# A change to a kernel

A Trainium2 kernel in raw Bass. Each change is traced through the code before it is run; then its result is given, and at the end why.

## The inputs

From the reference program:

~~~python
D_MODEL = 1024
BATCH = 1
SEQ = 512
DEPTH = 2
DEC_BATCH = 1
DEC_SEQ = 256
PAST_LEN = 128
N_MIXERS = 2
N_A = (DEPTH + 1) // 2
N_B = DEPTH // 2
CHUNK = 64
EPS = 1e-6
MLSTM_HEADS = 4
MLSTM_QK = D_MODEL // 2
MLSTM_V = D_MODEL
MLSTM_DK = MLSTM_QK // MLSTM_HEADS
MLSTM_DV = MLSTM_V // MLSTM_HEADS
MLSTM_IN = 2 * MLSTM_QK + 2 * MLSTM_V + 4 * MLSTM_HEADS
M_INIT = -1e30
GLA_HEADS = 4
GLA_K = D_MODEL // 2
GLA_V = D_MODEL
GLA_DK = GLA_K // GLA_HEADS
GLA_DV = GLA_V // GLA_HEADS
GLA_RANK = 16
GLA_TAU = 16.0
GLA_IN = 2 * GLA_K + 2 * GLA_V + 2 * GLA_RANK
D_FF = ((8 * D_MODEL // 3 + 255) // 256) * 256
kernel_name = "bidir_mlstm_gla_hybrid_encoder"
_drawn_inputs = setup_inputs
def setup_inputs(seed: int = 0) -> dict:
    key = jax.random.key(seed)
    ks = jax.random.split(key, 20)
    f32 = jnp.float32
    nrm = lambda k, s, sc: jax.random.normal(k, s, f32) * sc
    gate_offset = jnp.repeat(jnp.array([0.0, 3.0, 0.0, 3.0], f32), MLSTM_HEADS)
    return {
        "x_prompt": nrm(ks[0], (BATCH, SEQ, D_MODEL), 1.0),
        "x_sample": nrm(ks[1], (DEC_BATCH, DEC_SEQ, D_MODEL), 1.0),
        "norm_mix_g": 1.0 + nrm(ks[2], (DEPTH, D_MODEL), 0.02),
        "norm_ffn_g": 1.0 + nrm(ks[3], (DEPTH, D_MODEL), 0.02),
        "norm_final_g": 1.0 + nrm(ks[4], (D_MODEL,), 0.02),
        "mlstm_w_in": nrm(ks[5], (N_A, D_MODEL, MLSTM_IN), D_MODEL ** -0.5),
        "mlstm_b_gate": gate_offset + nrm(ks[6], (N_A, 4 * MLSTM_HEADS), 0.1),
        "mlstm_head_g": 1.0 + nrm(ks[7], (N_A, MLSTM_V), 0.02),
        "mlstm_w_out": nrm(ks[8], (N_A, MLSTM_V, D_MODEL), MLSTM_V ** -0.5),
        "gla_w_in": nrm(ks[9], (N_B, D_MODEL, GLA_IN), D_MODEL ** -0.5),
        "gla_w_a2": nrm(ks[10], (N_B, 2, GLA_RANK, GLA_K), GLA_RANK ** -0.5),
        "gla_b_a": nrm(ks[11], (N_B, 2, GLA_K), 0.1),
        "gla_head_g": 1.0 + nrm(ks[12], (N_B, GLA_V), 0.02),
        "gla_w_out": nrm(ks[13], (N_B, GLA_V, D_MODEL), GLA_V ** -0.5),
        "ffn_w_gu": nrm(ks[14], (DEPTH, D_MODEL, 2 * D_FF), D_MODEL ** -0.5),
        "ffn_w_down": nrm(ks[15], (DEPTH, D_FF, D_MODEL), D_FF ** -0.5),
    }
def setup_inputs(seed=0):
    import zlib
    import numpy as np
    out = dict(_drawn_inputs(seed))
    spreads = {}
    factors = {'norm_ffn_g': 2.774,
     'norm_final_g': 2.872,
     'mlstm_head_g': 3.997,
     'gla_b_a': 2.954,
     'gla_head_g': 6.312}
    for name, (base, spread) in spreads.items():
        noise = np.random.default_rng([zlib.crc32(name.encode()), seed]).standard_normal(out[name].shape)
        drawn = base * np.exp(spread * noise) if base else spread * noise
        out[name] = __import__('jax').numpy.asarray(drawn.astype(out[name].dtype))
    for name, factor in factors.items():
        out[name] = (out[name] * factor).astype(out[name].dtype)
    return out
~~~

## The kernel

This version passes the check below. Parts that the changes do not touch are left out, as marked.

~~~python
from contextlib import ExitStack
import concourse.bass as bass
from concourse import mybir
F32 = mybir.dt.float32
F32R = mybir.dt.float32r
ALU = mybir.AluOpType
ACT = mybir.ActivationFunctionType
P = 128
SEQS = (512, 256)
T = sum(SEQS)
HT = T // 2
TT = T // P
# ... lines 13 to 25 left out
BLOCKS = (2, 4, 4, 4, 4, 4)
PAIRS = 8 + sum(BLOCKS) // 2 + 2 * len(BLOCKS)
PQ, PK, PVAL, PO, POUT = 0, 1, 2, 4, 6
PGU = tuple(8 + sum(BLOCKS[:b]) // 2 + 2 * b for b in range(len(BLOCKS)))
PDN = tuple(p + nb // 2 for p, nb in zip(PGU, BLOCKS))
FFP = sum(BLOCKS) // 2
FAST = tuple(sum(BLOCKS[:b]) // 2 - 1 for b in range(len(BLOCKS)))
# ... lines 33 to 41 left out
FIRST_T = (0, 0, 0, 0, 4, 4)
LAST_T = (3, 3, 3, 3, 5, 5)
# ... lines 44 to 70 left out
def build(nc, x_prompt, x_sample, norm_mix_g, norm_ffn_g, norm_final_g,
# ... lines 72 to 78 left out
    with ExitStack() as ctx:
# ... lines 80 to 112 left out
        with ExitStack() as r:
            s_tmp = sb("s_tmp", [P, 2, 4, P], F32, r)
# ... lines 115 to 180 left out
        def w_block(s, r, kk):
            return raw[s][:, 4 * kk:4 * kk + 4, r * P:(r + 1) * P]
        def unit(w, j):
            return w[j // 4][:, 2 * (j % 4):2 * (j % 4) + 2, :].rearrange("p a (b n) -> p (a b) n", b=2)
        def w_source(s, j):
            return (w_block(s, 0, 0), s_tmp[:, 1, :, :], s_tmp[:, 0, :, :], w_block(s, 0, 1),
                    w_block(s, 1, 0), w_block(s, 1, 1), w_block(s, 0, 0))[j]
# ... lines 188 to 207 left out
        raw_loaded = [sem(f"raw_loaded{s}") for s in range(2)]
# ... lines 209 to 220 left out
        ss_done, ln_done, rstd_done = sem("ss_done"), sem("ln_done"), sem("rstd_done")
# ... lines 222 to 245 left out
        op_sum, op_hi, op_lo, p_done = sem("op_sum"), sem("op_hi"), sem("op_lo"), sem("p_done")
# ... lines 247 to 251 left out
        def _(sp):
# ... lines 253 to 258 left out
            def load_w(q, s, src, wait=True):
                if wait:
                    sp.wait_ge(w_lo_ready, 2 * q + s - 1)
                sp.dma_start(raw[s][:, 0:src.shape[1], :], src).then_inc(raw_loaded[s], 16)
            sp.dma_start(raw[0][:, 0:4, :], w_in[0][:, 0:4, 0:W]).then_inc(first_raw, 16)
            sp.dma_start(raw[0][:, 4:8, :], w_in[0][:, 4:8, 0:W]).then_inc(raw_loaded[0], 16)
# ... lines 265 to 281 left out
            def load_gate(L, h):
                n = 2 * (PAIRS * L + PO) + h
                sp.wait_ge(w_lo_ready, n if h else n - 1)
                sp.dma_start(raw[0][:, :, :], w_in[L][:, :, (2 * PO + h) * W:(2 * PO + h + 1) * W]
                             ).then_inc(raw_loaded[h % 2], 16)
            def load_out(L, s, src):
                sp.dma_start(raw[s][:, :, :], src).then_inc(raw_loaded[s], 16)
            for L in range(2):
# ... lines 290 to 322 left out
                for b, nb in enumerate(BLOCKS):
                    c0 = sum(BLOCKS[:b])
                    with sp.Fori(0, nb // 2) as i:
                        for s in range(2):
                            load_w(i + q0 + PGU[b], s, w_gu[L][:, :, bass.ds(i * W + (s * DFF + c0 * P), W)])
# ... lines 328 to 344 left out
        def _(pe):
            def mm(out, lhsT, rhs, start, stop):
                return nc.tensor.matmul(out, lhsT, rhs, start=start, stop=stop)
            def side_by_side(groups, parts, half, kdim, before=None, k_from=0, k_end=True):
                r_hi, r_lo = parts
                lasts = []
                for k in range(k_from, kdim):
                    if before is not None:
# ... lines 353 to 382 left out
            def sum_squares(e, half):
                pe.wait_ge(sq_acc, 16 * e - 2 + 2 * half)
                mm(bank[3 * half][:, 0:HT], ones[:, :], sq_sum[:, half, :], True, True).then_inc(ss_done, 1)
# ... lines 386 to 389 left out
            def fast_tile(q, s, sp, L=None):
# ... lines 391 to 403 left out
                pe.wait_ge(op_lo, 6 * u + 1)
                product(0, 0, *h_parts(0, 0)).then_inc(p_done, 1)
                if L is not None:
                    pe.wait_ge(t_lo, 2 * L + 1)
                pe.wait_ge(op_lo, 6 * u + 2)
                product(1, 1, *t_parts(2)).then_inc(p_done, 1)
                if L is not None:
                    pe.wait_ge(t_low_pool, 2 * L + 2)
                pe.wait_ge(op_lo, 6 * u + 3)
                product(2, 2, *t_parts(3)).then_inc(p_done, 1)
                pe.wait_ge(op_lo, 6 * u + 4)
                product(3, 3, *h_parts(1, 0)).then_inc(p_done, 1)
                if L is not None:
                    pe.wait_ge(t_lo, 2 * L + 2)
                pe.wait_ge(op_lo, 6 * u + 5)
                pe.wait_ge(c_read, 6 * u + 1)
                product(4, 0, *t_parts(1)).then_inc(p_done, 1)
                pe.wait_ge(op_lo, 6 * u + 6)
# ... lines 422 to 438 left out
            def input_sum(half):
                pe.wait_ge(x_diag, 3 * (half + 1))
                pe.wait_ge(vec_ready, half + 1)
                mm(bank[7][:, 0:HT], ones[:, :], sq_sum[:, half, :], True, True).then_inc(ss_done, 1)
# ... lines 443 to 515 left out
            def mlstm(q0):
                fill = gate_filler(q0)
                def scores(h, tiles):
# ... lines 519 to 524 left out
                    for j in tiles:
                        first, last_t = FIRST_T[j] * P, (LAST_T[j] + 1) * P
                        out = bank[j][:, :] if j < 4 else bank[5][:, (j - 4) * 256:(j - 3) * 256]
                        mm(out, k_of[h][:, j * P:(j + 1) * P], q_of[h][:, first:last_t], True, True
# ... lines 529 to 723 left out
            for L in range(2):
# ... lines 725 to 818 left out
                for b, nb in enumerate(BLOCKS):
                    n_pairs = nb // 2
                    start = 0
                    if b == 0:
                        q = q0 + PGU[0]
# ... lines 824 to 838 left out
                    if b == 1:
                        for s in range(2):
                            fast_tile(q0 + PGU[1], s, 10 * L, L)
                        start = 1
                    for i in range(start, n_pairs):
                        for s in range(2):
                            fast_tile(i + q0 + PGU[b], s, i + (10 * L + FAST[b]))
                    f0 = 4 * (FFP * L + sum(BLOCKS[:b]) // 2) + 4
# ... lines 847 to 852 left out
                    if b + 1 < len(BLOCKS):
# ... lines 854 to 891 left out
        def _(act):
            def split(q, s, wait=True, nb=KC):
                act.wait_ge(raw_loaded[s], 16 * (q + 1))
# ... lines 895 to 897 left out
            def split_gate(L, h):
                n = PAIRS * L + PO
                act.wait_ge(raw_loaded[h % 2], 16 * (n + h // 2 + 1))
# ... lines 901 to 911 left out
            def high(s, out, src=None):
                act.wait_ge(ht_ready, s + 1)
                nc.scalar.copy(out, ht[:, s % 4, :] if src is None else src).then_inc(hi_ready, 1)
            def fast_high(q, s, u, j, after_plain=False):
                if j == 0:
                    act.wait_ge(raw_loaded[s], 16 * (q + 1))
# ... lines 918 to 923 left out
                if j == 1:
                    act.wait_ge(op_sum, 4 * u + 3)
                if j == 6:
                    act.wait_ge(op_sum, 4 * u + 4)
# ... lines 928 to 931 left out
            def fast_pair(q, sp, nb, b, i):
                for s in range(2):
                    u = 2 * sp + s
                    nq, ns = (q, 1) if s == 0 else (q + 1, 0)
                    plain = nb is not None and s == 1
# ... lines 937 to 940 left out
                    if not plain:
                        fast_high(nq, ns, u + 1, 0)
                        fast_high(nq, ns, u + 1, 1)
                        fast_high(nq, ns, u + 1, 2)
# ... lines 945 to 950 left out
                    else:
                        fast_high(nq, ns, u + 1, 3)
                    if s == 1:
                        a_high(0, at_done, 4 * sp + 1, b, i)
                    if not plain:
                        fast_high(nq, ns, u + 1, 4)
# ... lines 957 to 961 left out
                    if not plain:
                        fast_high(nq, ns, u + 1, 5)
# ... lines 964 to 968 left out
                    if not plain:
                        fast_high(nq, ns, u + 1, 6)
# ... lines 971 to 982 left out
            def first_pair(L, q):
# ... lines 984 to 993 left out
                split(q + 1, 0, nb=BLOCKS[0])
# ... lines 995 to 998 left out
                split(q + 1, 1, nb=BLOCKS[0])
# ... lines 1000 to 1009 left out
            def norm_rstd(e, half):
                act.wait_ge(ss_done, 2 * e + half + 1)
# ... lines 1012 to 1019 left out
            def squares(q, e, ns):
                for n in ns:
# ... lines 1022 to 1025 left out
                    if c == 0:
                        act.wait_ge(ss_done, 2 * (e - 1) + g // 2 + 1)
# ... lines 1028 to 1044 left out
            def take(q, s, g, b=None):
                act.wait_ge(mm_done[s], 4 * q + (g + 1))
                return bank[4 * s + g if b is None else b][:, 0:HT]
# ... lines 1048 to 1259 left out
            act.wait_ge(raw_loaded[0], 16)
# ... lines 1261 to 1268 left out
            for L in range(2):
# ... lines 1270 to 1306 left out
                split(q0 + PVAL + 1, 1)
                if L == 1:
                    exponentials(0, 0)
                    softplus(0, 1, ht[:, 2:4, :])
                take_values(1, 0)
                split_gate(L, 0)
                if L == 1:
                    exponentials(0, 1)
                    softplus(1, 0, qe[:, 1, 0, :])
                take_values(1, 1)
                (gla if L else mlstm)()
                split(q0 + POUT + 1, 0)
                split(q0 + POUT + 1, 1)
                split(q0 + PGU[0], 0)
                norm(2 * L + 1, q0 + PGU[0])
                for b, nb in enumerate(BLOCKS):
                    n_pairs = nb // 2
                    if b == 0:
                        first_pair(L, q0 + PGU[0])
                    for i in range(1 if b == 0 else 0, n_pairs):
                        fast_pair(i + q0 + PGU[b], i + 10 * L + FAST[b], nb if i == n_pairs - 1 else None,
                                  b, i)
                    if L == 0 and b == 0:
                        act.wait_ge(gate_w_loaded, 32)
                        act.wait_ge(gw_zero, 2)
                        src = gate_raw[:, :, :].rearrange("p k (b r) -> p k b r", b=1)
                        dst = g_hi[:, :, :].rearrange("p k (b r) -> p k b r", b=4)[:, :, 0:3, :]
                        nc.scalar.copy(dst, src.to_broadcast([P, KC, 3, 2 * RANK])).then_inc(gw_hi, 1)
                    if L == 0 and b == 1:
                        act.wait_ge(a2_loaded, 16 * 6)
                        act.wait_ge(gw_lo, 3)
                        nc.scalar.copy(w_a2[:, :, :], w_a2_raw[:, :, :]).then_inc(a2_split, 1)
                    if b + 1 < len(BLOCKS):
                        for s in range(2):
                            split(q0 + PDN[b] + 1, s, nb=nb)
                        if b == 0:
                            first_operands(L, q0 + PGU[1])
                        for j in range(7 if b else 0):
                            fast_high(q0 + PGU[b + 1], 0, 2 * (10 * L + FAST[b + 1]), j, True)
                    else:
                        q = q0 + PDN[b]
                        log_exp_table()
                        squares(q, 2 * L + 2, range(0, 4))
                        split(q + 1, 0, nb=nb)
                        squares(q, 2 * L + 2, range(4, 8))
                        split(q + 1, 1, nb=nb)
                        squares(q, 2 * L + 2, range(8, 12))
                        if L == 0:
                            split(PAIRS, 0)
                        squares(q, 2 * L + 2, range(12, 15))
                if L == 0:
                    norm(2, PAIRS)
            def token_rms(half):
                ts = slice(3 * half, 3 * half + 3)
                act.wait_ge(tok_sum, half + 1)
                nc.scalar.activation(rms[:, 0, ts], bank[0 if half == 0 else 5][:, ts], ACT.Sqrt,
                                     bias=eps_col[:, 0:1], scale=1.0 / D).then_inc(rms_done, 1)
            nc.scalar.preload_act_table(ACT.Sqrt)
            act.wait_ge(sq_acc, 63)
            token_rms(0)
            act.wait_ge(taken[1], 8 * PAIRS)
            nc.scalar.activation(sq_new[:, :], xT[:, KC - 1, halves[1]], ACT.Square).then_inc(last_sq, 1)
            for t in range(TT):
                if t == 2:
                    token_rms(1)
                act.wait_ge(rms_inv, t // 3 + 1)
                act.wait_ge(fin_t, 2 * t + 1)
                nc.scalar.mul(y_tok[:, t, 0:512], bank[1 + 2 * t % 4][:, :], rms[:, 1, t:t + 1]
                              ).then_inc(fin_copied[0], 1)
        @block.vector
        def _(dve):
            V = nc.vector
            def split(q, s, nb=KC):
                dve.wait_ge(w_hi_ready, 2 * q + s + 1)
                V.tensor_tensor(w_lo[s][:, 0:nb, :], raw[s][:, 0:nb, :], w_hi[s][:, 0:nb, :].bitcast(F32),
                                ALU.subtract).then_inc(w_lo_ready, 1)
            def split_gate(L, h):
                dve.wait_ge(w_hi_ready, 2 * (PAIRS * L + PO) + h + 1)
                V.tensor_tensor(w_lo[0][:, :, :], raw[0][:, :, :], w_hi[0][:, :, :].bitcast(F32),
                                ALU.subtract).then_inc(w_lo_ready, 1)
# ... lines 1387 to 1404 stand in the diff
                else:
# ... lines 1406 to 1416 stand in the diff
                hi, lo = [a_part(part, 2 * i + g % 2, b)[:, halves[g // 2]] for part in range(2)]
                V.tensor_tensor(lo, at[:, g, :], hi.bitcast(F32), ALU.subtract).then_inc(a_ready, 1)
            def fast_pair(q, sp, f, nb, b, i):
                for s in range(2):
                    u = 2 * sp + s
                    nq, ns = (q, 1) if s == 0 else (q + 1, 0)
                    plain = nb is not None and s == 1
                    dst = at if s else sg
                    p1, v, u1, u2 = u_tmp[:, 0, :], u_tmp[:, 1, :], rstd[:, 0, :], rstd[:, 1, :]
                    out = [bank[4 * s + b][:, 0:HT] for b in range(4)]
                    def times(n, g):
# ... lines 1428 to 1434 stand in the diff
                    if u:
                        dve.wait_ge(taken[1 - s], 4 * q + 4 * s)
                    V.tensor_tensor(u1, p1, out[1], ALU.add).then_inc(c_read, 1)
                    if not plain:
                        fast_low(nq, ns, u + 1, 1)
                    dve.wait_ge(p_done, 6 * u + 3)
                    dve.wait_ge(c_read, 6 * u + 1)
                    V.tensor_tensor(u2, u1, out[2], ALU.add).then_inc(c_read, 1)
                    if not plain:
                        fast_low(nq, ns, u + 1, 2)
                    dve.wait_ge(p_done, 6 * u + 4)
                    if s == 0:
                        dve.wait_ge(taken[1], 4 * q)
                        if sp:
                            dve.wait_ge(at_done, 4 * sp)
                    else:
                        dve.wait_ge(a_ready, 4 * f + 4)
                    V.tensor_tensor(dst[:, 0, :], p1, out[3], ALU.add).then_inc(c_read, 1)
                    if not plain:
                        fast_low(nq, ns, u + 1, 3)
                    if s == 1:
                        dve.wait_ge(c_read, 6 * u + 3)
                        times(1, 0)
                    if plain:
                        split(q + 1, 0, nb)
                    dve.wait_ge(p_done, 6 * u + 5)
                    dve.wait_ge(c_read, 6 * u + 2)
                    V.tensor_tensor(v, u1, out[0], ALU.add).then_inc(c_read, 1)
                    V.tensor_tensor(dst[:, 3, :], u2, out[0], ALU.add).then_inc(c_read, 1)
                    if not plain:
                        fast_low(nq, ns, u + 1, 4)
                    if s == 1:
                        dve.wait_ge(c_read, 6 * u + 5)
                        times(2, 3)
                        a_low(f, 1, 0, b, i)
                    dve.wait_ge(p_done, 6 * u + 6)
                    V.tensor_tensor(dst[:, 1, :], u2, out[1], ALU.subtract).then_inc(c_read, 1)
                    if not plain:
                        fast_low(nq, ns, u + 1, 5)
                    if s == 1:
                        dve.wait_ge(c_read, 6 * u + 6)
                        times(3, 1)
                        a_low(f, 2, 3, b, i)
                        if plain:
                            a_low(f, 3, 1, b, i)
                    dve.wait_ge(mm_done[s], 4 * q + 4)
                    dve.wait_ge(c_read, 6 * u + 4)
                    V.tensor_tensor(dst[:, 2, :], v, out[2], ALU.add).then_inc(taken[s], 4)
                    if not plain:
                        fast_low(nq, ns, u + 1, 6)
                    if s == 1:
                        dve.wait_ge(taken[1], 4 * q + 4)
                        times(4, 2)
                        if not plain:
                            a_low(f, 3, 1, b, i)
                        a_low(f, 4, 2, b, i)
                    if plain:
                        split(q + 1, 1, nb)
            def t_low(L, n, i):
                dve.wait_ge(t_hi, 4 * L + i)
                hi, lo = [p.rearrange("p (h c) t -> p h c t", h=2) for p in t_parts(n)]
                V.tensor_tensor(lo, t_source(n), hi.bitcast(F32), ALU.subtract).then_inc(t_lo, 1)
            def first_pair(L, q, f, e):
                def times(g):
                    dve.wait_ge(mm_done[1], 4 * q + (g + 1))
                    dve.wait_ge(taken[0], 4 * q + (g + 1))
                    dve.wait_ge(a_ready, 4 * f + 4)
                    V.tensor_tensor(at[:, g, :], sg[:, g, :], bank[4 + g][:, 0:HT], ALU.mult).then_inc(taken[1], 1)
                times(0)
                times(1)
                dve.wait_ge(lo_ready, NORM_S[e] + 16)
                b11, b12, b21, b22 = h_block(0, 0), h_block(0, 1), h_block(1, 0), h_block(1, 1)
                V.tensor_tensor(b11, b12, b11, ALU.subtract).then_inc(t_sum, 1)
                dve.wait_ge(t_sum, 4 * L + 1)
                V.tensor_tensor(b12, b22, b12, ALU.subtract).then_inc(t_sum, 1)
                dve.wait_ge(t_sum, 4 * L + 2)
                V.tensor_tensor(b22, b22, b11, ALU.subtract).then_inc(t_sum, 1)
                dve.wait_ge(t_sum, 4 * L + 3)
                V.tensor_tensor(b21, b22, b21, ALU.subtract).then_inc(t_sum, 1)
                split(q + 1, 0, BLOCKS[0])
# ... lines 1515 to 1521 left out
                split(q + 1, 1, BLOCKS[0])
            def norm_both(e, half, k0, k1):
                def low(c):
# ... lines 1525 to 1527 left out
                    V.tensor_tensor(h_lo[:, c, halves[half]], src, h_hi[:, c, halves[half]].bitcast(F32),
                                    ALU.subtract).then_inc(lo_ready, 1)
# ... lines 1530 to 1535 left out
            def last_square(e, n):
                dve.wait_ge(group_sq, GROUP_SQ[e] + (n - 12 if e % 2 else n - 1))
                dve.wait_ge(sq_acc, 16 * (e - 1) + n)
                V.tensor_tensor(sq_sum[:, n // 14, :], sq_sum[:, n // 14, :], sg[:, n % 4, :], ALU.add
# ... lines 1540 to 1552 left out
            def add_residual(q, s, g, c):
# ... lines 1554 to 1561 left out
                V.tensor_tensor(x, x, src, ALU.add).then_inc(taken[s], 1)
# ... lines 1563 to 1571 left out
            def mlstm():
                row = (lambda d, h: 32 * d + h)
                def weights(h, k, piece):
# ... lines 1575 to 1579 left out
                    first = FIRST_T[j] * P
                    src = bank[j][:, t0 - first:t0 - first + w] if j < 4 else \
                        bank[5][:, (j - 4) * 256 + t0 - first:(j - 4) * 256 + t0 - first + w]
# ... lines 1583 to 1600 left out
                def finish(n):
# ... lines 1602 to 1609 left out
                    else:
                        dve.wait_ge(fin_done, 12 * (n // 12) + OUTS.index((0, t)) + 1)
                        V.scalar_tensor_tensor(out=out, in0=b[:, 0:DV], scalar=dn[:, 1:2], in1=out,
                                               op0=ALU.mult, op1=ALU.add).then_inc(fin_done, 1)
# ... lines 1614 to 1647 left out
            def logits(h, d, banks, out):
                for half in range(2):
                    dve.wait_ge(z_ready, 4 * h + 2 * d + half + 1)
                    V.tensor_scalar(out[half], bank[banks[half]][:, 0:HT],
                                    b_a[:, 4 * d + h:4 * d + h + 1], None, ALU.add).then_inc(z_taken, 1)
# ... lines 1653 to 1656 left out
            def log_gates(h, d, z, soft, sums):
                dve.wait_ge(z_ln, 2 * h + d + 1)
                V.scalar_tensor_tensor(out=soft, in0=z, scalar=0.0, in1=soft, op0=ALU.min, op1=ALU.subtract
# ... lines 1660 to 1663 left out
                for t in range(TT):
                    lo = t * P
                    ts = slice(lo, lo + P) if d == 0 else slice(lo + P - 1, lo - 1 if t else None, -1)
                    V.tensor_tensor_scan(sums[:, ts], ones[:, :], soft[:, ts], 0.0,
                                         ALU.mult, ALU.add).then_inc(scanned, 1)
            def pivots(h, d, sums):
# ... lines 1670 to 1678 left out
                V.tensor_tensor(step_log[:, d, 0, :], b_t[:, cur, end], piv[:, d, cur], ALU.subtract
                                ).then_inc(step_ready, 1)
                dve.wait_ge(step_ready, 2 * n + 1)
                V.tensor_tensor(step_log[:, d, 1, :], step_log[:, d, 0, :], piv[:, d, nxt], ALU.add
                                ).then_inc(step_ready, 1)
                c = piv[:, d, :].rearrange("p (c a) -> p c a", a=1).to_broadcast([P, TT, P])
                V.tensor_tensor(b_t, b_t, c, ALU.subtract
# ... lines 1686 to 1691 left out
            def gla():
                def states(h, d):
# ... lines 1694 to 1698 left out
                    for i in (1, 2):
# ... lines 1700 to 1702 left out
                        V.tensor_tensor(st, s_piv[:, d, i - 1, :], u[i], ALU.add).then_inc(state_step, 1)
                        dve.wait_ge(state_step, 4 * n + 2 * i - 1)
                        V.tensor_scalar(s_piv[:, d, i, :], st, f[i], None, ALU.mult).then_inc(state_step, 1)
                def sum_directions(h, g):
# ... lines 1707 to 1709 left out
                    V.tensor_tensor(a[:, :, 0, :], a[:, :, 0, :], a[:, :, 1, :], ALU.add).then_inc(a_summed, 1)
# ... lines 1711 to 1771 left out
            V.tensor_tensor(sel[:, :], ident[0:100, 0:36], ident[0:100, 64:100], ALU.add)
# ... lines 1773 to 1796 left out
            V.tensor_tensor(w_lo[0][:, 0:4, :], raw[0][:, 0:4, :], w_hi[0][:, 0:4, :].bitcast(F32), ALU.subtract
                            ).then_inc(first_lo, 1)
            for a in range(2):
# ... lines 1800 to 1803 left out
                V.tensor_tensor(lo, src, hi.bitcast(F32), ALU.subtract).then_inc(gw_lo, 1)
# ... lines 1805 to 1807 left out
            V.tensor_tensor(h_lo[:, 0, halves[0]], ht[:, 0, :], h_hi[:, 0, halves[0]].bitcast(F32), ALU.subtract
# ... lines 1809 to 1814 left out
            V.tensor_tensor(w_lo[0][:, 4:8, :], raw[0][:, 4:8, :], w_hi[0][:, 4:8, :].bitcast(F32), ALU.subtract
# ... lines 1816 to 1828 left out
            def gates_taken(L, half):
                dve.wait_ge(gate_mm, 2 * L + half + 1)
                if L == 0:
                    dve.wait_ge(bias_loaded, 64)
                    V.tensor_scalar(g_pre[0:100, halves[half]], bank[4 + half][0:100, 0:HT],
                                    gate_bias[0:100, 0:1], None, ALU.add).then_inc(gate_rows, 1)
                else:
# ... lines 1836 to 1838 left out
                    V.tensor_tensor(dst[64:96, :], src[64:96, :], dst[64:96, :].bitcast(F32), ALU.subtract
                                    ).then_inc(gate_rows, 1)
            for L in range(2):
# ... lines 1842 to 1861 left out
                if L == 0:
# ... lines 1863 to 1866 left out
                    step(V.scalar_tensor_tensor(out=g_log[0:36, :], in0=g_pre[64:100, :], scalar=0.0,
                                                in1=g_soft[64:100, :], op0=ALU.min, op1=ALU.subtract))
                    dve.wait_ge(gate_dve, 1)
                    for p in (slice(0, 36), slice(32, 36)):
                        for n_s, (a, b) in enumerate(((0, SEQS[0]), (SEQS[0], T))):
                            ts = slice(a, b) if p.start == 0 else slice(b - 1, a - 1 if a else None, -1)
                            step(V.tensor_tensor_scan(g_cum[p, ts], ones[p, 0:1].to_broadcast([p.stop - p.start, b - a]),
                                                      g_log[p, ts], 0.0, ALU.mult, ALU.add))
                        dve.wait_ge(gate_dve, 3 if p.start == 0 else 5)
                    dve.wait_ge(gw_zero, 1)
                    step(V.tensor_tensor(g_cols[0:36, :], g_pre[0:36, :], g_cum[0:36, :], ALU.subtract))
                    dve.wait_ge(gate_dve, 6)
                    for p in (slice(0, 36), slice(32, 36)):
                        for a, b in ((0, SEQS[0]), (SEQS[0], T)):
                            ts = slice(a, b) if p.start == 0 else slice(b - 1, a - 1 if a else None, -1)
                            step(V.tensor_tensor_scan(g_soft[p, ts], ones[p, 0:1].to_broadcast([p.stop - p.start, b - a]),
                                                      g_cols[p, ts], M_INIT, ALU.mult, ALU.max))
                        dve.wait_ge(gate_dve, 8 if p.start == 0 else 10)
                    step(V.tensor_tensor(g_log[0:36, :], g_cum[0:36, :], g_soft[0:36, :], ALU.add))
                    V.memset(rows_m[32:64, :].bitcast(mybir.dt.uint32), 0).then_inc(rows_hi, 1)
                    dve.wait_ge(rows_hi, 1)
                    V.tensor_copy(rows_m[0:36, :], g_soft[0:36, :]).then_inc(rows_hi, 1)
                    dve.wait_ge(rows_hi, 2)
                    V.tensor_tensor(rows_m[64:100, :], g_soft[0:36, :], rows_m[0:36, :].bitcast(F32), ALU.subtract)
                    V.memset(v_all[:, :, :, DV:DV + 1], 1.0).then_inc(v_ones, 1)
                split(q0 + PVAL + 1, 0)
                if L == 0:
                    dve.wait_ge(cols_t, 1)
                    for k in range(2):
                        V.tensor_copy(cols[:, 3 * k:3 * k + 3, :],
                                      bank[3 + 4 * k][:, 0:300].rearrange("p (t r) -> p t r", t=3)).then_inc(cols_ready, 1)
                else:
                    dve.wait_ge(scanned, TT)
                    logits(0, 1, (3, 7), [ht[:, 0, :], ht[:, 1, :]])
                    first_gates(1)
                split(q0 + PVAL + 1, 1)
                if L == 1:
                    dve.wait_ge(x_kept, 32)
                    head_logits(1, (0,))
                    minus_abs(1, 0, ke[:, 1, 0, :], qe[:, 1, 0, :])
                split_gate(L, 0)
                (gla if L else mlstm)()
                def last_pair(q, c, e, back=False):
                    if back:
                        dve.wait_ge(x_back[2], 16 * (L + 1))
                    for g in range(4):
                        add_residual(q, 0, g, c + g % 2)
                    if back:
                        dve.wait_ge(x_back[3], 16 * (L + 1))
                    add_residual(q, 1, 0, c + 2)
                    dve.wait_ge(w_hi_ready, 2 * (q + 1) + 1)
                    V.tensor_tensor(w_lo[0][:, 0:4, :], raw[0][:, 0:4, :], w_hi[0][:, 0:4, :].bitcast(F32),
                                    ALU.subtract)
                    add_residual(q, 1, 1, c + 3)
                    V.tensor_tensor(w_lo[0][:, 4:8, :], raw[0][:, 4:8, :], w_hi[0][:, 4:8, :].bitcast(F32),
                                    ALU.subtract).then_inc(w_lo_ready, 1)
                    last_square(e, 13)
                    add_residual(q, 1, 2, c + 2)
                    norm_both(e, 0, 0, 3)
                    add_residual(q, 1, 3, c + 3)
                    norm_both(e, 0, 3, 6)
                    last_square(e, 14)
                    last_square(e, 15)
                    norm_both(e, 0, 6, KC)
                    split(q + 1, 1)
                    if e == 2:
                        gates_taken(1, 0)
                    norm_both(e, 1, 0, KC)
                def final_pair(q):
                    def scaled(c, half):
                        V.tensor_scalar(y_fin[:, c, halves[half]], xT[:, c, halves[half]], gain[4][:, c:c + 1], None,
                                        ALU.mult).then_inc(fin_scaled, 1)
                    for g in range(4):
                        add_residual(q, 0, g, 4 + g % 2)
                    dve.wait_ge(taken[0], 4 * q + 4)
                    for half in range(2):
                        for c in range(6):
                            scaled(c, half)
                    for g in range(4):
                        add_residual(q, 1, g, 6 + g % 2)
                        dve.wait_ge(taken[1], 4 * q + g + 1)
                        scaled(6 + g % 2, g // 2)
                def pair(q, c, back=False, fast=None, nb=KC, first=None):
                    if back:
                        dve.wait_ge(x_back[0], 16 * (L + 1))
                    for g in range(4):
                        add_residual(q, 0, g, c + g % 2)
# ... lines 1954 to 1960 stand in the diff
                        dve.wait_ge(x_back[1], 16 * (L + 1))
                    for g in range(4):
                        add_residual(q, 1, g, c + (2 + g % 2))
                    if fast is None:
                        split(q + 1, 1, nb)
                    else:
                        for j in range(2, 7):
                            fast_low(q + 1, 0, fast, j)
                            if first and j == 3:
                                t_low(L, 1, 4)
                pair(q0 + POUT, 0, True)
                last_pair(q0 + POUT + 1, 4, 2 * L + 1, True)
                for b, nb in enumerate(BLOCKS):
                    n_pairs = nb // 2
                    f0 = FFP * L + sum(BLOCKS[:b]) // 2
                    if b == 0:
                        first_pair(L, q0 + PGU[0], f0, 2 * L + 1)
                    for i in range(1 if b == 0 else 0, n_pairs):
                        fast_pair(i + q0 + PGU[b], i + 10 * L + FAST[b], i + f0, nb if i == n_pairs - 1 else None, b, i)
                    if L == 0 and b == 0:
                        dve.wait_ge(gw_hi, 3)
                        src = gate_raw[:, :, :].rearrange("p k (b r) -> p k b r", b=1)
                        hi = g_hi[:, :, :].rearrange("p k (b r) -> p k b r", b=4)[:, :, 0:3, :]
                        lo = g_lo[:, :, :].rearrange("p k (b r) -> p k b r", b=4)[:, :, 0:3, :]
                        V.tensor_tensor(lo, src.to_broadcast([P, KC, 3, 2 * RANK]), hi.bitcast(F32), ALU.subtract
                                        ).then_inc(gw_lo, 1)
                    if L == 0 and b == 1:
                        dve.wait_ge(a2_split, 1)
                        w = w_a2[32:64, :, :]
                        V.tensor_tensor(w, w_a2_raw[32:64, :, :], w.bitcast(F32), ALU.subtract).then_inc(a2_split, 1)
                    pair(q0 + PDN[b], 0, nb=nb)
                    if b + 1 < len(BLOCKS):
                        pair(q0 + PDN[b] + 1, 4, fast=2 * (10 * L + FAST[b + 1]), first=None if b else 1)
                    else:
                        if L == 0:
                            last_pair(q0 + PDN[b] + 1, 4, 2)
                        else:
                            final_pair(q0 + PDN[b] + 1)
            def token_inverse(half):
                ts = slice(3 * half, 3 * half + 3)
                dve.wait_ge(rms_done, half + 1)
                V.reciprocal(rms[:, 1, ts], rms[:, 0, ts]).then_inc(rms_inv, 1)
                dve.wait_ge(rms_inv, half + 1)
            token_inverse(0)
            for t in range(TT):
                if t == 2:
                    token_inverse(1)
                dve.wait_ge(fin_t, 2 * t + 2)
                V.tensor_scalar(y_tok[:, t, 512:D], bank[1 + (2 * t + 1) % 4][:, :], rms[:, 1, t:t + 1], None,
                                ALU.mult).then_inc(fin_copied[1], 1)
        @block.gpsimd
        def _(pool):
            G = nc.gpsimd
            sq_steps = [1]
            def square(src, first, half, n):
                if first:
                    G.tensor_tensor(sq_sum[:, half, :], src, src, ALU.mult).then_inc(sq_acc, 1)
                    return
                pool.wait_ge(sq_acc, n)
                G.tensor_tensor(sq_new[:, :], src, src, ALU.mult).then_inc(sq_mul, 1)
                sq_steps[0] += 1
                pool.wait_ge(sq_mul, sq_steps[0])
                G.tensor_tensor(sq_sum[:, half, :], sq_sum[:, half, :], sq_new[:, :], ALU.add).then_inc(sq_acc, 1)
            def low(s, out, hi, src=None):
                pool.wait_ge(hi_ready, s + 1)
                G.tensor_tensor(out, ht[:, s % 4, :] if src is None else src, hi.bitcast(F32), ALU.subtract).then_inc(lo_ready, 1)
            def norm_low(e, half, chunks=range(KC)):
                for c in chunks:
                    low(NORM_S[e] + 8 * half + c, h_lo[:, c, halves[half]], h_hi[:, c, halves[half]],
                        h_chunk(c, half) if e % 2 else None)
# ... lines 2031 to 2036 stand in the diff
                    c = 4 * i + 2 * s + g % 2
                    if c == 0 and e % 2:
                        pool.wait_ge(ss_done, 2 * (e - 1) + g // 2 + 1)
                    pool.wait_ge(taken[s], 4 * (q + i) + g + 1)
                    if e % 2:
                        square(xT[:, c, halves[g // 2]], c == 0, g // 2, 16 * (e - 1) + n)
                    elif c:
                        pool.wait_ge(group_sq, GROUP_SQ[e] + max(1, n - 1))
                        pool.wait_ge(sq_acc, 16 * (e - 1) + n)
                        G.tensor_tensor(sq_sum[:, g // 2, :], sq_sum[:, g // 2, :], sg[:, n % 4, :], ALU.add
                                        ).then_inc(sq_acc, 1)
            def causal(ap, d, tiles, done):
                sign = 1 if d == 0 else -1
                pat = [[sign, P]] if tiles == 1 else [[0, tiles], [sign, P]]
                G.affine_select(out=ap, in_=ap, pattern=pat, compare_op=ALU.is_ge, fill=0.0, base=0,
                                channel_multiplier=-sign).then_inc(done, 1)
            def mlstm():
                def masks(h, piece):
                    for k, (d, j) in enumerate(PIECES[piece]):
                        pool.wait_ge(exp_done, 12 * h + 4 * piece + k + 1)
                        c = OFF[d, j] + (0 if d == 0 else span(d, j)[1] - P)
                        causal(decay[h % 2][:, d, c:c + P], d, 1, mask_done)
                for piece in range(3):
                    masks(0, piece)
                for h in range(NH):
                    if h + 1 < NH:
                        masks(h + 1, 0)
                        masks(h + 1, 1)
                    if h:
                        y_low(0, h - 1, 0)
                        y_low(0, h - 1, 1)
                    if h + 1 < NH:
                        masks(h + 1, 2)
                    if h:
                        y_low(0, h - 1, 2)
                        y_low(0, h - 1, 3)
                for g in range(4):
                    y_low(0, NH - 1, g)
            def gla():
                def scale_qk(h, d):
                    for i, (part, of) in enumerate(((qe, q_of), (ke, k_of))[:2 if h else 1]):
                        pool.wait_ge(e_ready, 6 * h + 3 * d + i + 2)
                        p = part[:, h % 2, d, :]
                        G.tensor_tensor(p, p, of[h], ALU.mult).then_inc(qk_ready, 1)
                def masks(h, g):
                    n = 3 * h + g
                    pool.wait_ge(a_taken, n + 1)
                    for d in range(2):
                        causal(a_sb[:, g, :, d, :], d, 2, a_masked)
                for d in range(2):
                    scale_qk(0, d)
                for h in range(NH):
                    for g in range(3):
                        masks(h, g)
                    if h + 1 < NH:
                        scale_qk(h + 1, 0)
                        scale_qk(h + 1, 1)
                    if h:
                        for g in range(4):
                            y_low(1, h - 1, g)
                for g in range(4):
                    y_low(1, NH - 1, g)
            G.memset(ident[:, :], 0.0).then_inc(sq_mul, 1)
            pool.wait_ge(sq_mul, 1)
            G.affine_select(out=ident[:, :], in_=ident[:, :], compare_op=ALU.not_equal, fill=1.0, base=0,
                            pattern=[[-1, P]], channel_multiplier=1).then_inc(consts, 1)
            G.memset(gate_bias[:, :], 0.0).then_inc(consts, 1)
            G.memset(den[:, :], 0.0).then_inc(a_ready, 4)
            G.memset(g_cols[:, :], 0.0)
            G.memset(g_hi[:, :, :].bitcast(mybir.dt.uint32), 0)
            G.memset(g_lo[:, :, :].bitcast(mybir.dt.uint32), 0).then_inc(gw_zero, 1)
            pool.wait_ge(lo_ready, 1)
            norm_low(0, 0, range(1, KC))
            norm_low(0, 1)
            for L in range(2):
                q0 = PAIRS * L
                (gla if L else mlstm)()
                squares(q0 + POUT, 2 * L + 1)
                for b, nb in enumerate(BLOCKS):
                    if b == 0:
                        for n, i in ((4, 3), (3, 2)):
# ... lines 2118 to 2127 stand in the diff
        "ffn_w_gu", "ffn_w_down"]
_OUTS = [(1, SEQS[0], D), (1, SEQS[1], D)]
def kernel(**inputs):
    import numpy as _np
    import concourse.bacc as _bacc
    from concourse.bass_utils import run_bass_kernel_spmd as _run
    nc = _bacc.Bacc("TRN2", target_bir_lowering=False, num_devices=1, dynamic_dma_scratch_size=1024)
    arrays, args = {}, []
    for name in _INS:
        a = _np.ascontiguousarray(inputs[name])
        arrays[f"in_{name}_dram"] = a
        args.append(nc.dram_tensor(f"in_{name}_dram", a.shape, mybir.dt.from_np(a.dtype), kind="ExternalInput").ap())
    for i, shape in enumerate(_OUTS):
        args.append(nc.dram_tensor(f"out_{i}_dram", shape, F32, kind="ExternalOutput").ap())
    build(nc, *args)
    r = _run(nc, [arrays], core_ids=[0])
    return tuple(r.results[0][f"out_{i}_dram"] for i in range(len(_OUTS)))
~~~

## The check

Each version is built for the chip and then run in the instruction-level simulator with its race detector on. The run must end, and the outputs must be finite and agree with the reference within bounds. A version can fail by a data race, a semaphore race, a deadlock, NaN or inf, wrong values, a read of memory that it has not written, or a refusal by the build. The simulator fills memory that was never written with NaN and refuses most reads of bytes that still belong to an earlier tile. The race detector takes semaphore waits and drains, with what follows from them, as order. Queue order serves between TensorE's matmuls and transposes, except in the row-tile case below; on another engine it does not order a compute instruction's write after an earlier compute instruction's read, whatever the distance. It also counts as data races, when nothing orders them, two engines on one PSUM bank and 32-partition quadrant, reads included; two matmuls from different row tiles of one tiling mode into one bank and quadrant; and two Pool instructions in which different Q7 cores both read or both write the same 16 partitions, the cores being counted from each operand's start partition. A wait on an engine's compute instruction covers its earlier compute instructions. Most reads of SBUF or PSUM bytes last written under another tensor's name are refused, padding included.

## Change 1, to the kernel above

~~~diff
--- before.py
+++ after.py
@@ -1387,18 +1387,6 @@
             def ring(s):
                 if s >= 4:
                     dve.wait_ge(lo_ready, s - 3)
-            def fast_sums(q, s, u, e=None):
-                if e is not None:
-                    dve.wait_ge(ss_done, 2 * e + 2)
-                dve.wait_ge(raw_loaded[s], 16 * (q + 1))
-                if u:
-                    dve.wait_ge(op_lo, 6 * u - 3)
-                    dve.wait_ge(op_sum, 4 * u)
-                V.tensor_tensor(s_tmp[:, 0, :, :], w_block(s, 0, 0), w_block(s, 1, 0), ALU.subtract).then_inc(op_sum, 1)
-                dve.wait_ge(op_sum, 4 * u + 1)
-                V.tensor_tensor(w_block(s, 1, 0), w_block(s, 1, 0), w_block(s, 1, 1), ALU.add).then_inc(op_sum, 1)
-                dve.wait_ge(op_sum, 4 * u + 2)
-                V.tensor_tensor(s_tmp[:, 1, :, :], w_block(s, 1, 0), w_block(s, 0, 0), ALU.subtract).then_inc(op_sum, 1)
             def fast_low(q, s, u, j):
                 if j < 6:
                     dve.wait_ge(op_hi, 6 * u + j + 1)
@@ -1406,11 +1394,6 @@
                     dve.wait_ge(w_hi_ready, 2 * q + s + 1)
                 V.tensor_tensor(unit(w_lo, j), w_source(s, j), unit(w_hi, j).bitcast(F32), ALU.subtract
                                 ).then_inc(op_lo if j < 6 else w_lo_ready, 1)
-                if j == 0:
-                    dve.wait_ge(op_sum, 4 * u + 3)
-                    dve.wait_ge(op_lo, 6 * u + 1)
-                    V.tensor_tensor(w_block(s, 0, 0), w_block(s, 0, 1), s_tmp[:, 1, :, :], ALU.subtract
-                                    ).then_inc(op_sum, 1)
             def a_low(f, n, g, b, i):
                 dve.wait_ge(a_hi_done, 4 * f + n)
                 dve.wait_ge(a_ready, 4 * f + n + 3)
@@ -1428,7 +1411,6 @@
                         dve.wait_ge(s_act, 4 * sp + n)
                         V.tensor_tensor(at[:, g, :], at[:, g, :], sg[:, g, :], ALU.mult).then_inc(at_done, 1)
                     if not plain:
-                        fast_sums(nq, ns, u + 1)
                         fast_low(nq, ns, u + 1, 0)
                     dve.wait_ge(p_done, 6 * u + 2)
                     dve.wait_ge(p_copied, u + 1)
@@ -1954,7 +1936,6 @@
                     if fast is None:
                         split(q + 1, 0, nb)
                     else:
-                        fast_sums(q + 1, 0, fast, None if first is None else 2 * L + 1)
                         fast_low(q + 1, 0, fast, 0)
                         fast_low(q + 1, 0, fast, 1)
                     if back:
@@ -2031,6 +2012,21 @@
             def y_low(L, h, g):
                 c, hs = 2 * h + g % 2, halves[g // 2]
                 low(Y_S[L] + 4 * h + g, y_lo[c][:, hs], y_hi[c][:, hs])
+            def weight_sums(q, s, u, e=None):
+                if e is not None:
+                    pool.wait_ge(ss_done, 2 * e + 2)
+                pool.wait_ge(raw_loaded[s], 16 * (q + 1))
+                if u:
+                    pool.wait_ge(op_lo, 6 * u - 3)
+                    pool.wait_ge(op_sum, 4 * u)
+                G.tensor_tensor(s_tmp[:, 0, :, :], w_block(s, 0, 0), w_block(s, 1, 0), ALU.subtract).then_inc(op_sum, 1)
+                pool.wait_ge(op_sum, 4 * u + 1)
+                G.tensor_tensor(w_block(s, 1, 0), w_block(s, 1, 0), w_block(s, 1, 1), ALU.add).then_inc(op_sum, 1)
+                pool.wait_ge(op_sum, 4 * u + 2)
+                G.tensor_tensor(s_tmp[:, 1, :, :], w_block(s, 1, 0), w_block(s, 0, 0), ALU.subtract).then_inc(op_sum, 1)
+                pool.wait_ge(op_sum, 4 * u + 3)
+                pool.wait_ge(op_lo, 6 * u + 1)
+                G.tensor_tensor(w_block(s, 0, 0), w_block(s, 0, 1), s_tmp[:, 1, :, :], ALU.subtract).then_inc(op_sum, 1)
             def squares(q, e):
                 for n in range(13 if e < 4 else 15):
                     i, s, g = n // 8, n // 4 % 2, n % 4
@@ -2118,10 +2114,17 @@
                             pool.wait_ge(t_hi, 4 * L + i)
                             hi, lo = [p.rearrange("p (h c) t -> p h c t", h=2) for p in t_parts(n)]
                             G.tensor_tensor(lo, t_source(n), hi.bitcast(F32), ALU.subtract).then_inc(t_low_pool, 1)
+                    for i in range(nb // 2 if b else 0):
+                        q, u = i + q0 + PGU[b], 2 * (i + 10 * L + FAST[b])
+                        weight_sums(q, 1, u + 1)
+                        if i < nb // 2 - 1:
+                            weight_sums(q + 1, 0, u + 2)
                     if L == 0 and b == 0:
                         G.memset(g_hi[:, :, :].bitcast(mybir.dt.uint32), 0)
                         G.memset(g_lo[:, :, :].bitcast(mybir.dt.uint32), 0).then_inc(gw_zero, 1)
                         G.memset(w_a2_raw[:, :, :], 0.0).then_inc(a2_zero, 1)
+                    if b + 1 < len(BLOCKS):
+                        weight_sums(q0 + PGU[b + 1], 0, 2 * (10 * L + FAST[b + 1]), None if b else 2 * L + 1)
                 squares(q0 + PDN[-1], 2 * L + 2)
 _INS = ["x_prompt", "x_sample", "norm_mix_g", "norm_ffn_g", "norm_final_g", "mlstm_w_in", "mlstm_b_gate",
         "mlstm_head_g", "mlstm_w_out", "gla_w_in", "gla_w_a2", "gla_b_a", "gla_head_g", "gla_w_out",
~~~

### Trace

1. Hunks in order.
- The DVE helper `fast_sums` goes. It made three subtract/add ops on `s_tmp` and `raw[s]`, with DVE waits on `ss_done`, `raw_loaded`, `op_lo` and `op_sum`.
- The `if j == 0` tail of `fast_low` goes. It was the fourth sum, into `w_block(s,0,0)`, with waits on `op_sum` and `op_lo`.
- The call in DVE `fast_pair` goes.
- The call in DVE `pair` goes, with its `ss_done` wait.
- Pool gains `weight_sums` with all four ops and the same thresholds.
- The Pool block loop calls it: units of block b first, then the first unit of block b+1.

2. Do the Pool calls give each unit once, in u order?
- BLOCKS gives PGU = 8, 11, 15, ... and FAST = -1, 0, 2, 4, 6, 8.
- L=0, b=0: the first loop is empty. The tail gives `weight_sums(11, 0, 0, 1)`.
- b=1: i=0 gives (11,1,u=1) and (12,0,u=2); i=1 gives (12,1,u=3). The tail gives (15,0,u=4).
- b=5: u=16 came from the previous tail, then 17, 18, 19, and no tail.
- L=1: the b=0 tail gives u=20 with e=3, and the last is 39.
- DVE `fast_low` uses u+1 when not `plain`, and `fast=2*(10L+FAST[b+1])` in `pair`: the same list with the same q and s. `op_sum` rises by 4 per unit, so every constant still fits.

3. Read-after-write on DVE: `fast_low` now reads other engines' results. Which wait covers each source?
- j=0 reads `w_block(s,0,0)` from the DMA. It waits `op_hi >= 6u+1`, and ACT waited `raw_loaded[s]` at j=0.
- j=1, 2 and 4 read `s_tmp[1]`, `s_tmp[0]` and the summed `w_block(s,1,0)`. ACT waits `op_sum >= 4u+3` at j=1, before its `op_hi` 6u+2, so the order carries to DVE.
- j=3 and 5 read unchanged blocks.
- j=6 reads the fourth sum. ACT waits `op_sum >= 4u+4`, and DVE then waits `w_hi_ready`.

4. Write-after-read on Pool: could a sum overwrite something still being read?
- Sum 2 overwrites `w_block(s,1,0)`, read by sum 1; the wait is `op_sum >= 4u+1`. ACT and DVE touch that block only at j=4, after sum 3.
- Sum 4 overwrites `w_block(s,0,0)`. Sums 1 and 3 are covered by `4u+3`. The j=0 readers are covered by `op_lo >= 6u+1`: DVE's low is done, and it waited for ACT's high.
- Sum 1 of u overwrites `s_tmp[0]`, whose last readers are j=2 of u-1. `op_lo >= 6u-3` equals 6(u-1)+3, so lows 0 to 2 are complete, ACT's highs before them.
- Sum 3 overwrites `s_tmp[1]`, read by low 1 and by sum 4 of u-1; `op_sum >= 4u` covers the latter.

5. Can SP reload `raw[s]` under a Pool sum? The load of (q+1,s) waits `w_lo_ready >= 2q+s+1`, which is DVE's j=6 low of (q,s). That follows ACT's `op_sum 4u+4`, so all four Pool ops are complete. The same chain prevents a later DMA increment from meeting the Pool's `raw_loaded` wait early. The semaphore reads a full 16 per load.

6. Does `s_tmp` share bytes with mixer tensors? Its `ExitStack` suggests it, and the allocations are left out. At u=0, Pool waits `ss_done >= 4` and `raw_loaded[0] >= 192`. That load waits `w_lo_ready >= 21`, a DVE split of pair 10, in block 0's down projection. It therefore covers DVE's earlier accesses and, through its inputs, ACT's and PE's mixer work. Pool's own earlier mixer reads are covered too, since their results fed that chain. In L=1 the wait is `ss_done >= 8` plus the matching load. Leaving the region, sum 4 of u=19 is observed by ACT at j=6 before the next mixer.

7. The removed DVE self-waits also covered earlier DVE reads, since a wait on an engine's compute instruction covers its earlier compute instructions. Which writes relied on them?
- `u1` overwrites `rstd[:,0,:]`, read by the previous unit's `v`. `taken[1-s] >= 4q+4s` is met by the previous unit's `dst[:,2]` op or, at a later block's first unit, by `add_residual` of the pair before.
- At u=0 that wait is skipped. `p_done >= 2` needs PE's second product, which needs `op_lo >= 2`, a DVE instruction issued after all norm reads. That closes it.
- `u2`: the `taken` wait covers its old readers, and `c_read >= 6u+1` supplies u1.
- `v`: its old reader is the previous `dst[:,2]`, covered by `taken`; its input `u1` by `c_read`.
- `sg` at s=0: `taken[1] >= 4q` and `at_done >= 4sp`. `at` at s=1: `a_ready >= 4f+4`.
- `times(1..4)` wait for `c_read` 6u+3, 6u+5, 6u+6 and `taken[1]`, each matching the dst it reads.
- `w_lo` rewrites come after `op_hi`. The removed waits observed DVE's sums and lows, loads and old statistics, not the PE product that reads `w_lo`. ACT's hidden waits at lines 918-923 are unchanged.
- In `pair`, the two sets of `add_residual` use different chunks, and the non-fast branch never had those waits.
- `t_low` waits `t_hi`.

8. Is there a cycle through Pool's in-order queue?
- ACT at (u+1, j=1) waits sums 1 to 3 of u+1. These need sum 4 of u, which needs `op_lo 6u+1`, and also `op_lo 6u+3`, fed by ACT highs of u already issued.
- The `gw_zero` and `a2_zero` memsets stand before the first `weight_sums`, so ACT's `gw_zero >= 2` is served first. `t_low_pool` is also earlier.
- `squares` for the last block comes after u=19, whose inputs do not depend on it.
- Pool's raw load for u=0 needs only splits of pair 10, not further Pool work.

9. Are the operands legal on Pool? All are fp32 SBUF, [128,4,128], starting at partition 0, with no PSUM. Each core keeps its own 16 partitions, so no cross-core overlap arises. The GPSIMD page of the Trainium skill says the cores are not mutually ordered by queue; here every dependent pair has an `op_sum` wait. `w_block` and `s_tmp` are defined in `build`'s scope. The arithmetic and operand order are unchanged, so values stay.

10. Weighing: no fault is found. The riskiest new access is Pool's write of `w_block(s,0,0)` beside the ACT and DVE j=0 reads; `pool.wait_ge(op_lo, 6 * u + 1)` closes it. Next is the loss of DVE self-waits before `u1` at u=0, closed by `p_done`. The remaining doubt lies in left-out lines, such as the aliasing of `s_tmp` and ACT's `first_operands`. The forecast is a pass.

Verdict before the run: it passes the check (chance of passing: 87 in 100).

### Result

The version passed the check. It also gave the right result on a Trainium2 chip.

## Why change 1 passed

A near version deadlocked:

~~~text
DeadlockException: Deadlock detected!
simulate(): machine quiescent with 10 timeline(s) still parked — deadlock:
  Core 0: PL waits for SP, SP waits for PL.
  The program has branches, so an instruction said to be still to come may never run.
  Core 0: PL is stuck at I-18274 (TensorTensor, kernel.py:2022): raw_loaded0 (Sem110) is 176 and must be >= 192. SP I-174 (DMACopy, kernel.py:262) would add 16, but comes 10 instructions after I-150, where SP is stuck; 29 more instructions would add to it.
[cut]
~~~

From that version to this one:

~~~diff
--- before.py
+++ after.py
@@ -2120,10 +2120,10 @@
                         if i < nb // 2 - 1:
                             weight_sums(q + 1, 0, u + 2)
-                    if b + 1 < len(BLOCKS):
-                        weight_sums(q0 + PGU[b + 1], 0, 2 * (10 * L + FAST[b + 1]), None if b else 2 * L + 1)
                     if L == 0 and b == 0:
                         G.memset(g_hi[:, :, :].bitcast(mybir.dt.uint32), 0)
                         G.memset(g_lo[:, :, :].bitcast(mybir.dt.uint32), 0).then_inc(gw_zero, 1)
                         G.memset(w_a2_raw[:, :, :], 0.0).then_inc(a2_zero, 1)
+                    if b + 1 < len(BLOCKS):
+                        weight_sums(q0 + PGU[b + 1], 0, 2 * (10 * L + FAST[b + 1]), None if b else 2 * L + 1)
                 squares(q0 + PDN[-1], 2 * L + 2)
 _INS = ["x_prompt", "x_sample", "norm_mix_g", "norm_ffn_g", "norm_final_g", "mlstm_w_in", "mlstm_b_gate",
~~~

The weak place is Pool's in-order queue. `weight_sums` for u=0 (q=11, s=0) waits `raw_loaded[0]` >= 16·12 = 192, so everything Pool issues later waits for that load.

What keeps it live is that `G.memset(g_lo...)...then_inc(gw_zero, 1)` and `G.memset(w_a2_raw...)...then_inc(a2_zero, 1)` stand before `if b + 1 < len(BLOCKS):`.

The near version put them after the call. Its message shows Pool parked with `raw_loaded0` at 176. The load that would give 192 comes 10 instructions after I-150, where SP is stuck waiting for Pool. SP's wait is not printed; likely it is for one of those memsets, such as `a2_zero`.

The printed code closes a second ring. ACT waits `gw_zero >= 2` before `split(q0 + PDN[b] + 1, s, nb=nb)`. For pair 10 that split feeds DVE's split, then `w_lo_ready >= 21`, which `load_w(11, 0)` needs.

The deciding rule, from the code and the message: an instruction behind a blocked wait on one queue cannot release that wait. In later blocks no memset follows the call. The `op_sum` and `op_lo` thresholds keep their values and order the moved reads and writes. The version also gave the right result on the chip.

The trace in hindsight. Step 8 decided it: it placed both memsets ahead of the first `weight_sums` and named ACT's `gw_zero >= 2`.

One sentence there is false: the load for u=0 "needs only splits of pair 10". SP must also get past an earlier wait on Pool, as the near run shows at I-150, and the pair 10 splits themselves follow ACT's wait on Pool's memset. Both are served in this order.

The unit list (0 to 39), 192, 21 and `6u-3` recount correctly. Steps 6, 7 and 8 leaned on left-out lines: the aliasing of `s_tmp`, ACT's waits and SP's order. The pass settles those doubts for the checker, and the chip gave the right result.

To carry over. When work that waits for a DMA load moves to another engine's in-order queue, list that queue's later increments, and check that neither the queue issuing the load nor the engines freeing its buffer wait for one of them first.
